# A change to a kernel

A Trainium2 kernel in raw Bass. Each change is traced through the code before it is run; then its result is given, and at the end why.

## The inputs

From the reference program:

~~~python
D_MODEL = 1024
BATCH = 1
SEQ = 256
DEPTH = 2
CHUNK = 64
N_MIXERS = 2
N_CONV_LAYERS = (DEPTH + 1) // 2
N_MLA_LAYERS = DEPTH // 2
D_FF = 2816
FFN_RES_WEIGHT = 0.5
CONV_WIDTH = 31
N_HEADS = 8
QK_NOPE = 128
QK_ROPE = 64
V_HEAD = 128
Q_LORA = 512
KV_LORA = 256
ROPE_THETA = 10000.0
Q_BLOCK = 128
RMS_EPS = 1e-6
POS_OFFSET_MAX = 65536
DEPTH_2 = 1
GRID_W = 64
CTX_LEN = 256
HG_HEADS = 4
HG_DK = 128
HG_DV = 128
HG_KEY = HG_HEADS * HG_DK
HG_VAL = HG_HEADS * HG_DV
HG_CHUNK = 64
ATT_HEADS = 8
ATT_KV_HEADS = 2
ATT_HEAD_DIM = 64
ATT_GROUPS = ATT_HEADS // ATT_KV_HEADS
ATT_Q = ATT_HEADS * ATT_HEAD_DIM
ATT_KV = ATT_KV_HEADS * ATT_HEAD_DIM
ROPE_AXIS_DIM = ATT_HEAD_DIM // 2
N_EXPERTS = 16
EC_CAPACITY_FACTOR = 2
EXPERT_FF = 1024
IN_SPLITS = (HG_KEY, HG_KEY, HG_KEY, HG_VAL, HG_VAL, ATT_Q, ATT_KV, ATT_KV, D_MODEL, D_MODEL)
IN_COLS = 3 * HG_KEY + 2 * HG_VAL + ATT_Q + 2 * ATT_KV + 2 * D_MODEL
N_MOD = 6
NORM_EPS = 1e-6
_drawn_inputs = setup_inputs
def setup_inputs(seed=0):
    out = dict(first_inputs(seed))
    for name, value in second_inputs(seed + 1).items():
        if name != "x":
            out[name + "_2"] = value
    return out
def setup_inputs(seed=0):
    import zlib
    import numpy as np
    out = dict(_drawn_inputs(seed))
    spreads = {}
    factors = {'ffn_norm1': 4.048,
     'mix_norm': 3.57,
     'ffn_norm2': 4.658,
     'conv_norm': 3.602,
     'mla_q_norm': 8.0,
     'mla_kv_norm': 8.0,
     'ctx_2': 4.542,
     'b_mod_2': 3.941,
     'norm2_g_2': 3.02,
     'hg_norm_g_2': 4.694,
     'q_norm_g_2': 8.0,
     'k_norm_g_2': 8.0}
    for name, (base, spread) in spreads.items():
        noise = np.random.default_rng([zlib.crc32(name.encode()), seed]).standard_normal(out[name].shape)
        drawn = base * np.exp(spread * noise) if base else spread * noise
        out[name] = __import__('jax').numpy.asarray(drawn.astype(out[name].dtype))
    for name, factor in factors.items():
        out[name] = (out[name] * factor).astype(out[name].dtype)
    return out
~~~

## The kernel

This version passes the check below. Parts that the changes do not touch are left out, as marked.

~~~python
from contextlib import ExitStack
import numpy as np
import concourse.bass as bass
from concourse import mybir
F32 = mybir.dt.float32
F32R = mybir.dt.float32r
I32 = mybir.dt.int32
U8 = mybir.dt.uint8
BF16 = mybir.dt.bfloat16
ALU = mybir.AluOpType
ACT = mybir.ActivationFunctionType
AX_X = mybir.AxisListType.X
P = 128
D = 1024
KD = D // P
T = 256
TT = T // P
FF = 2816
EPS = 1e-6
SLOTS = 6
SLOT = 2048
FF_CHUNK = 256
FF_STEPS = FF // FF_CHUNK
CONV_W = 31
# ... lines 25 to 31 stand in the diff
CHUNK = 64
N_MOD = 6
HG_HEADS = 4
ATT_HEADS, ATT_HD, ATT_KV = 8, 64, 2
ATT_SCALE = ATT_HD ** -0.5
EXPERTS, CAP, EFF = 16, 32, 1024
LEVELS = [64, 32, 16, 8, 4, 2, 1]
ROUND_WIDE, ROUND_DIAG = len(LEVELS), len(LEVELS) + 1
ROUNDS = len(LEVELS) + 2
STREAM = [("ffn0", 33), ("pw1", 8), ("mod_conv", 10), ("pw2", 4), ("mod_gap", 2), ("ffn1", 33), ("ffn2", 33),
          ("mod_mla", 2), ("mla_a", 4), ("mod_latent", 2), ("uq", 4), ("ukv", 2), ("mod_rope", 2), ("mla_o", 4),
          ("ffn3", 33), ("mod_final", 2), ("w_in", 25), ("branch", 4), ("w_out", 4), ("experts", 12 * EXPERTS)]
FIRST = {}
_at = 0
for _name, _n in STREAM:
    FIRST[_name] = _at
    _at += _n
FOUR_FROM = FIRST["mod_final"]
PLACE = [n % SLOTS if n < FOUR_FROM else (n - FOUR_FROM) % 4 for n in range(FIRST["experts"])]
# ... lines 51 to 54 left out
HALF_BUFS = 4
# ... lines 56 to 61 left out
X_PIECES = {"ffn0": 4, "pw1": 4, "pw2": 4, "ffn1": 4, "ffn2": 4, "mla": 4, "mla_q": 1, "mla_kv": 1, "ffn3": 4}
X_BEFORE = {name: sum(list(X_PIECES.values())[:i]) for i, name in enumerate(X_PIECES)}
NORMS = ("ffn0", "conv_in", "conv_out", "context", "ffn1", "ffn2", "mla", "mla_q", "mla_kv", "ffn3", "tokens", "final1")
NORM = {name: i + 1 for i, name in enumerate(NORMS)}
SQ_PIECES = {name: 4 if name in ("conv_out", "tokens") else 0 if name == "final1" else 1 for name in NORMS}
SQ_ALL = sum(SQ_PIECES.values())
SQ_BEFORE = {name: sum(SQ_PIECES[m] for m in NORMS[:i]) for i, name in enumerate(NORMS)}
# ... lines 69 to 81 left out
MLA_PREVIOUS = {("mla_a", 2): ("mla_a", 0), ("mla_a", 3): ("mla_a", 1), ("uq", 2): ("uq", 0), ("uq", 3): ("uq", 1),
# ... lines 83 to 98 left out
def constant_table():
# ... lines 100 to 132 left out
    at = 0
# ... lines 134 to 149 left out
def build(nc, x, positions, ffn_norm1, ffn1_w1, ffn1_w3, ffn1_w2, mix_norm, ffn_norm2, ffn2_w1, ffn2_w3, ffn2_w2,
# ... lines 151 to 162 left out
    with ExitStack() as ctx:
# ... lines 164 to 166 left out
        def sem(name):
            if name not in sems:
                sems[name] = ctx.enter_context(nc.semaphore(name))
            return sems[name]
        ps = ctx.enter_context(nc.psum_tensor("banks", [P, 8, 512], F32))
        def banks(first, n):
            return ps[:, first:first + n, :].rearrange("p b c -> p (b c)")
# ... lines 174 to 179 left out
        squares = sb("squares", [P, KD, 2 * T])
        roots_at = -(-nc.sbuf_base // 32) * 32
        roots = sb("roots", [P, 4 * T])
        std, rstd = roots[:, 0:2 * T], roots[:, 2 * T:4 * T]
# ... lines 184 to 209 left out
        zero_w = sb("zero_w", [P, 512], BF16)
# ... lines 211 to 218 left out
        LOW = (ARENA - HALF_BUFS * SLOT - 2 * KD * T - 8 * T) // 8 * 8
        def split_tensor(name, shape, first):
            return nc.alloc_sbuf_tensor_at(name, shape, F32R, offset=arena_at + 4 * first)
        w_split = split_tensor("w_split", [P, HALF_BUFS, 2, SLOT // 2], LOW)
        x_split = split_tensor("x_split", [P, 2, KD, T], LOW + HALF_BUFS * SLOT)
# ... lines 224 to 227 left out
        ident, ones = const("ident"), const("ones")
# ... lines 229 to 245 left out
        PAD = CONV_W - 1
        WIDE = T + CONV_W - 3
        conv_in, glu_sig = r1.take(6, PAD + T + 1), r1.take(2, 2 * T)
        shifted_1, shifted_2 = r1.take(2, 4, WIDE), r1.take(2, 4, WIDE)
        cond_pad = r1.take(KD, 32)
        mod_rows = gated[:, 0, :].rearrange("p (r c) -> p r c", r=2)
        conv_acc = xn[:, :, T:2 * T]
# ... lines 253 to 282 left out
        mla_x = split_tensor("mla_x", [P, 2, KD, T], 12 * T)
# ... lines 284 to 306 left out
        def mla_hi(name, j, o):
            hi = mla_room(name, j)
# ... lines 309 to 321 left out
        x_hi = nc.alloc_sbuf_tensor_at("x_hi", [P, KD, 2 * T], F32R, offset=ring_at + 4 * 4 * SLOT)
# ... lines 323 to 326 left out
        def w_hi(s):
            if s in (14, 16, 18, 20):
                return x_hi[:, :, 0:T]
            own = 0 if s < 12 and s % 2 == 1 or s == 13 else 1
# ... lines 331 to 365 left out
        GROUP = 4
# ... lines 367 to 395 left out
        half_done = sem("half_done")
# ... lines 397 to 401 left out
        def wait_done(eng, n, more=0):
            if n in HALF:
                eng.wait_ge(half_done, HALF[n] + 2 + more)
# ... lines 405 to 439 left out
        def _(sp):
# ... lines 441 to 452 left out
            def rows_in(names):
                for name, rows, row, a in names:
                    src = as_rows(a)
                    sp.dma_start(rows[row:row + src.shape[0], :], src
                                 ).then_inc(sem("first_gains_in" if row < ROWS_FIRST and rows is rows_a else "rows_in"), 16)
# ... lines 458 to 513 left out
            def mod_chunk(c):
                for half in range(2):
                    n = MOD_SLOT[c] + half
                    load(n, w_mod_2[0].rearrange("(k p) c -> p k c", p=P)[:, 4 * half:4 * half + 4, 512 * c:512 * c + 512],
                         slot(n).rearrange("p (k c) -> p k c", k=4))
# ... lines 519 to 526 left out
                    sp.dma_start(shifted[p][32 * first:32 * first + 32].rearrange("p a g t -> p (a g) t"),
                                 kept[p - 1].rearrange("c a g t -> c (a g) t")[:, :, first:first + WIDE]
                                 ).then_inc(sem(f"pair_shifted_{p}"), 16)
            mod_chunk(0)
            mod_chunk(1)
            keep_pair(1)
            shift_pair(1)
            mod_chunk(2)
# ... lines 535 to 542 stand in the diff
            mod_chunk(5)
            ffn(1)
            ffn(2)
            mod_chunk(6)
            for j in range(4):
                cols(FIRST["mla_a"] + j, mla_w_a[0], 256 * j, 256 if j < 3 else ROPE, KD)
            mod_chunk(7)
            for j in range(4):
# ... lines 551 to 553 left out
            mod_chunk(8)
# ... lines 555 to 557 left out
            mod_chunk(9)
# ... lines 559 to 621 left out
        def _(pe):
            mm = pe.matmul
            def done(ins):
                ins.then_inc(slot_free, 1)
            def wait_split(n, o, more_slots=0):
                if o == 0:
                    pe.wait_ge(sem("half_split"), HALF[n] // 2 + 1 + more_slots)
                else:
                    pe.wait_ge(slot_free, n + 1 + more_slots)
            def mm3(out_, n, o, k, moving, start, stop, **kw):
                hi, lo = half_part(n, o, 0)[:, k, :], half_part(n, o, 1)[:, k, :]
                mm(out_, hi, moving(0), start=start, stop=False, **kw)
                mm(out_, hi, moving(1), start=False, stop=False, **kw)
                return mm(out_, lo, moving(0), start=False, stop=stop, **kw)
            def wait_x(name, pieces=None):
                pe.wait_ge(sem("x_split_ready"), X_BEFORE[name] + (pieces or X_PIECES[name]))
# ... lines 638 to 653 left out
            def sum_squares(m, k_tiles, n, bank, first=0, weights=None, at=0):
                per = k_tiles // SQ_PIECES[m]
                for i in range(k_tiles):
                    if i % per == 0:
                        pe.wait_ge(sem("squares_ready"), SQ_BEFORE[m] + i // per + 1)
                    w = ones[:, 0:P] if weights is None else weights[:, i:i + 1].to_broadcast([P, P])
                    last = mm(ps[:, bank, 0:n], w, squares[:, first + i, at:at + n],
                              start=(i == 0), stop=(i == k_tiles - 1))
                last.then_inc(sem("sumsq_ready"), 1)
# ... lines 663 to 665 left out
            x_in = xn[:, :, T:2 * T]
            def ffn(f):
                n0 = FIRST[f"ffn{f}"]
                steps = FF_STEPS * f
                def norm_sums():
# ... lines 671 to 673 left out
                    last.then_inc(sem("sumsq_ready"), 1)
                def clear(b):
                    if f > 0:
                        pe.wait_ge(sem("h_updated"), 4 * (UPDATES[f] - 1) + b + 1)
                    mm(banks(b, 1), zero_w[:, 0:P], zero_w[:, :], start=True, stop=False, skip_group_check=True)
                def up(n, bank, more, first=False, between=None):
                    for o in range(2):
# ... lines 681 to 690 left out
                        last.then_inc(half_done, 1)
                def down(n, c, more_slot, more, final=False):
                    pe.wait_ge(sem("hid_split_ready"), steps + c + 1 + more)
                    for o in range(2):
# ... lines 695 to 701 left out
                        last.then_inc(half_done, 1)
# ... lines 703 to 710 left out
                up(n0 + 1, 6, 0, between=norm_sums if f == 0 else None)
                pe.wait_ge(sem("std_ready"), NORM[f"ffn{f}"])
                if f == 1:
                    pe.wait_ge(sem("mod_copied"), 6)
                with pe.Fori(0, FF_STEPS // 2) as i:
                    for j in range(2):
                        n = n0 + 2 + 3 * j
                        b = 4 + (1 + j) % 2
                        up(n, b, 6 * i)
# ... lines 720 to 734 stand in the diff
                    wait_full(pe, n)
                    per = half_cols // P
                    for o in range(per):
                        tile = j * per + o
                        for k in range(k_tiles):
                            if halves is not None and tile == 0 and k % 4 == 0:
                                pe.wait_ge(sem(halves), k // 4 + 1)
# ... lines 742 to 748 left out
            pe.transpose(ps[:, 5, 0:N_ROWS_B], rows_b, ident[0:N_ROWS_B, 0:N_ROWS_B])
            pe.transpose(ps[:, 5, N_ROWS_B:N_ROWS_B + N_ROWS_A], rows_a, ident[0:N_ROWS_A, 0:N_ROWS_A])
            for k in range(KD):
                last = pe.transpose(ps[:, 6, k * CONV_W:(k + 1) * CONV_W], rows_dw[:, k * P:k * P + P],
                                    ident[0:CONV_W, 0:CONV_W])
            last.then_inc(sem("pe_mark"), 1)
            for j in range(KD):
# ... lines 756 to 764 stand in the diff
                    wait_full(pe, n)
                    for j in range(4):
                        last = mm(ps[32 * j:32 * j + 32, bank, :], cond[:, 4 * half + j, :],
                                  slot(n)[:, 512 * j:512 * j + 512], start=(half == 0), stop=(half == 1))
                    done(last)
            def turn_mod(c, rows, bank, column):
                pe.wait_ge(sem("mod_copied"), c + 1)
                for b in range(4):
                    last = mm(ps[:, bank, column + 2 * b:column + 2 * b + 2], rows[:, c % 2, P * b:P * b + P],
                              const("cond_sel"), start=True, stop=True)
                last.then_inc(sem("mod_turned"), 1)
            def taps(pair):
                pe.wait_ge(sem(f"pair_shifted_{pair}"), 4 * 16)
                for a in range(2):
                    j = 2 * pair + a
                    pe.wait_ge(sem("taps_spread"), j - 1)
                    for m in range(8):
                        for g in range(4):
                            last = mm(ps[32 * g:32 * g + 32, PAIR_BANK[pair], a * T:a * T + T],
                                      tap_room(j)[:, g, 32 * m:32 * m + 32], shifted[pair][:, a, g, 4 * m:4 * m + T],
                                      start=(m == 0), stop=(m == 7))
                last.then_inc(sem("pe_mark"), 1)
            def early_mod(c):
                if c >= 2:
                    pe.wait_ge(sem("mod_copied"), c - 1)
                mod_product(c, cond_pad, 5 + c % 2)
                if c >= 1:
                    turn_mod(c - 1, mod_rows, 4, T + 8 * (c - 1))
            pe.wait_ge(sem("cond_ready"), 1)
            early_mod(0)
            taps(1)
            early_mod(1)
            pe.wait_ge(sem("root_applied"), KD // 2)
            taps(2)
            early_mod(2)
            pe.wait_ge(sem("taps_copied"), 2)
            pe.wait_ge(sem("ctx_in"), 16)
            for k in range(KD):
                for t in range(TT):
                    last = pe.transpose(ps[:, k // 2, (k % 2) * T + t * P:(k % 2) * T + t * P + P],
# ... lines 805 to 820 stand in the diff
            pe.wait_ge(sem("mod_ready"), 2)
            mod_product(5, cond_pad, 5)
            ffn(1)
            ffn(2)
            def wait_part(name, j, o):
                pe.wait_ge(sem("w_rest_ready"), MLA_BEFORE[name, j] + o + 1)
            def mla_norm_sums():
                pe.wait_ge(sem("squares_added"), 4)
                for k in range(2):
                    last = mm(ps[:, 4, 0:T], ones[:, 0:P], squares[:, k, 0:T], start=(k == 0), stop=(k == 1))
                last.then_inc(sem("sumsq_ready"), 1)
            mod_product(6, cond_late, 5)
            for j in range(3):
                hi, lo = mla_room("mla_a", j), mla_place("mla_a", j, ring_r)
# ... lines 835 to 852 left out
            hi, lo = mla_hi("mla_a", 3, 0), mla_place("mla_a", 3, ring_r)
# ... lines 854 to 863 left out
            for j in range(4):
# ... lines 865 to 869 left out
                hi, lo = mla_room("uq", j), mla_place("uq", j, ring_r)
# ... lines 871 to 885 left out
            for j in range(2):
                hi, lo = mla_room("ukv", j), mla_place("ukv", j, ring_r)
# ... lines 888 to 941 left out
            def mla_product(j, o, first, end):
                wait_part("mla_o", j, o)
                hi, lo = mla_room("mla_o", j), mla_place("mla_o", j, ring_r)
# ... lines 945 to 988 left out
            def project(step):
# ... lines 990 to 1007 left out
                if name == "i":
                    wait_rest(s, 1)
                    lo = w_rest[:, PLACE[n], :, :]
# ... lines 1011 to 1021 left out
                for o in {"ak": (0,), "av": (1,)}.get(name, (0, 1)):
# ... lines 1023 to 1025 left out
                    for k in range(KD):
                        if step == 1 and o == 0 and k == 4:
                            pe.wait_ge(sem("x_parts"), 4)
                        hi, lo = w_hi_half(s, o)[:, k, :], w_lo_half(s, o)[:, k, :]
# ... lines 1030 to 1036 left out
            for step in range(EARLY):
# ... lines 1038 to 1040 left out
                if step == 2:
# ... lines 1042 to 1044 left out
                    last.then_inc(sem("sumsq_ready"), 1)
                if step == ROUND_AT - 1:
                    pe.wait_ge(sem("std_ready"), NORM["final1"])
# ... lines 1048 to 1175 left out
            def routed(first):
                for k in range(first, first + 4):
                    g = 32 * (k % 4)
                    if k % 2 == 0:
                        pe.wait_ge(sem("h_updated"), 4 * 6 + k // 2 + 1 + (k == KD - 2))
# ... lines 1181 to 1199 left out
            pe.wait_ge(sem("h_updated"), 4 * 6 + 3)
# ... lines 1201 to 1204 left out
            for a in range(2):
                pe.wait_ge(sem("squares_ready"), SQ_ALL + 4 + a)
# ... lines 1207 to 1228 left out
            pe.wait_ge(sem("std_ready"), len(NORMS) + 1)
# ... lines 1230 to 1265 left out
            def expert(e):
                group, own = e // GROUP, slice((e % GROUP) * CAP, (e % GROUP) * CAP + CAP)
# ... lines 1268 to 1299 left out
                for k in range(4):
                    for half in range(2):
                        own = ident.rearrange("p (j half s) -> p half j s", half=2, s=CAP)[:, half, :, :]
# ... lines 1303 to 1328 left out
        def _(act):
            fn = act.activation
            act.wait_ge(sem("gains_ready"), 1)
            def square(src, first, n):
                k_tiles = src.shape[1]
                fn(squares[:, first:first + k_tiles, 0:n], src, ACT.Square).then_inc(sem("squares_ready"), 1)
            def square_pieces(before):
                fn(small[:, 28:29], eps_col[:, 0:1], ACT.Sqrt)
                for piece in range(4):
                    act.wait_ge(sem("h_updated"), before + piece + 1)
                    square(h[:, 2 * piece:2 * piece + 2, :], 2 * piece, T)
            def root(m, bank, dim, region=0, n=T, eps=eps_col):
                act.wait_ge(sem("sumsq_ready"), NORM[m])
                fn(std[:, region:region + n], ps[:, bank, 0:n], ACT.Sqrt, bias=eps[:, 0:1],
                   scale=1.0 / dim).then_inc(sem("std_ready"), 1)
            x_in = xn[:, :, T:2 * T]
            def split_hi(n, o, columns=True, more_halves=0, more_full=0):
                q = HALF[n] + o
                if q >= HALF_BUFS:
                    act.wait_ge(half_done, q - HALF_BUFS + 1 + more_halves)
# ... lines 1349 to 1354 left out
            def mod_copy(c, rows, bank):
                wait_done(act, MOD_SLOT[c] + 1)
                if c >= 2 and c != 6:
                    act.wait_ge(sem("mod_turned"), c - 1)
                fn(rows[:, c % 2, :], ps[:, bank, :], ACT.Copy).then_inc(sem("mod_copied"), 1)
            def start_products(n0, gain, updates, norm, bank):
                if n0 not in (FIRST["ffn0"], FIRST["ffn1"]):
                    split_hi_slot(n0)
                if n0 == FIRST["ffn1"]:
                    wait_done(act, FIRST["pw2"] + 3)
                elif n0 - 1 in HALF:
                    wait_done(act, n0 - 2)
                for k in range(KD):
# ... lines 1368 to 1373 left out
                    elif k % 2 == 0:
                        act.wait_ge(sem("h_updated"), 4 * (updates - 1) + k // 2 + 1)
                    src = x_banks[:, k, :] if n0 == FIRST["ffn0"] else h[:, k, :]
                    ins = fn(x_split[:, 0, k, :], src, ACT.Copy, scale=gain[:, k:k + 1])
                    if k % 2 == 1:
                        ins.then_inc(sem("x_hi"), 1)
# ... lines 1380 to 1419 left out
            def gains(name, layer):
                return vec_a[:, ROWS_A[name] + KD * layer:ROWS_A[name] + KD * layer + KD]
            def shift(m, c, half, row=0):
                for k in range(KD):
                    if k % 2 == 0:
                        act.wait_ge(sem("piece_normed"), NORM_PIECES[m] + k // 2 + 1)
                    o = xn[:, k, half * T:half * T + T]
                    ins = fn(o, o, ACT.Identity, bias=mod[:, row + k, c:c + 1])
                    if k % 2 == 1:
                        ins.then_inc(sem("modulated"), 1)
# ... lines 1430 to 1442 left out
            for i in range(KD // 2):
                if 0 < i < KD // 2 - 1:
                    split_hi_slot(FIRST["pw1"] + 2 * i + 2)
                    split_hi_slot(FIRST["pw1"] + 2 * i + 3)
                act.wait_ge(sem("glu_gate_scaled"), i + 1)
                fn(glu_sig[:, i % 2, :], glu_sig[:, i % 2, :], ACT.Sigmoid).then_inc(sem("glu_sig_ready"), 1)
            def take_taps(pair):
                act.wait_ge(sem("pe_mark"), PE_MARK[f"taps_summed_{pair}"])
                fn(conv_acc[:, 2 * pair:2 * pair + 2, :], ps[:, PAIR_BANK[pair], :].rearrange("p (a t) -> p a t", t=T),
                   ACT.Copy).then_inc(sem("taps_copied"), 1)
            def square_pair(pair):
                if pair > 0:
                    act.wait_ge(sem("taps_copied"), pair)
                square(conv_acc[:, 2 * pair:2 * pair + 2, :], 2 * pair, T)
            mod_copy(0, mod_rows, 5)
            fn(small[:, 28:29], eps_col[:, 0:1], ACT.Sqrt)
            take_taps(1)
            square_pair(1)
            mod_copy(1, mod_rows, 6)
# ... lines 1462 to 1484 stand in the diff
            split_hi_slot(FIRST["pw2"] + 3)
            act.wait_ge(sem("floor_logits"), 1)
            fn(lb_tmp[:, 0:2], lb_tmp[:, 0:2], ACT.Exp).then_inc(sem("floor_exp"), 1)
            split_hi_slot(FIRST["ffn1"])
            shift("context", 1, 0)
            fn(cond_late, cond_pad, ACT.Copy)
            ffn(1, gains("ffn_norm2", 0))
            ffn(2, gains("ffn_norm1", 1))
            def mla_weights(name, j, parts=(0, 1)):
                if 0 in parts:
                    if (name, j) in MLA_PREVIOUS:
                        before, i = MLA_PREVIOUS[name, j]
                        wait_done(act, FIRST[before] + i)
# ... lines 1498 to 1504 left out
            for k in range(KD):
                if k % 2 == 0:
                    act.wait_ge(sem("h_updated"), 4 * 3 + k // 2 + 1)
                ins = fn(mla_x[:, 0, k, :], h[:, k, :], ACT.Copy, scale=gains("mix_norm", 1)[:, k:k + 1])
                if k % 2 == 1:
                    ins.then_inc(sem("x_hi"), 1)
# ... lines 1511 to 1521 left out
            fn(lat_hi[:, 0:4, :], latent_n[:, 0:4, :], ACT.Copy).then_inc(sem("x_hi"), 1)
# ... lines 1523 to 1527 left out
            fn(lat_hi[:, 4:6, :], latent_n[:, 4:6, :], ACT.Copy).then_inc(sem("x_hi"), 1)
# ... lines 1529 to 1535 left out
            def take_keys(j):
                wait_done(act, FIRST["ukv"] + j)
                fn(k_nope[:, 4 * j:4 * j + 4, :].rearrange("p a t -> p (a t)"), banks(UKV_KEYS, 2), ACT.Copy)
                for t in range(TT):
                    ins = fn(v_tok[:, t, 4 * j:4 * j + 4, :].rearrange("p a v -> p (a v)"), ps[:, UKV_VALUES[j][t], :], ACT.Copy)
                ins.then_inc(sem("ukv_taken"), 1)
# ... lines 1542 to 1592 left out
            for g in range(4):
                act.wait_ge(sem("modulated"), SHIFTED["tokens"] + g + 1)
                fn(x_hi[:, 2 * g:2 * g + 2, T:2 * T], x_in[:, 2 * g:2 * g + 2, :], ACT.Copy).then_inc(sem("x_rounded"), 1)
            for g in range(2):
                fn(x_hi[:, 4 * g:4 * g + 4, 0:T], xn[:, 4 * g:4 * g + 4, 0:T], ACT.Copy).then_inc(sem("x_rounded"), 1)
# ... lines 1598 to 1663 left out
            fn(key_dec_t.rearrange("p d s c -> p (d s c)"), banks(0, 4), ACT.Copy).then_inc(sem("key_dec_t_ready"), 1)
            act.wait_ge(sem("pe_mark"), PE_MARK["att_sumsq"])
            fn(att_rinv, banks(4, 4), ACT.Ln, bias=eps_col[:, 0:1], scale=1.0 / ATT_HD).then_inc(sem("att_log"), 1)
# ... lines 1667 to 1669 left out
            fn(state0.rearrange("p d h v -> p (d h v)"), banks(2, 2), ACT.Copy).then_inc(sem("state_ready"), 1)
# ... lines 1671 to 1677 left out
            fn(o_sq.rearrange("p a t -> p (a t)"), banks(2, 2), ACT.Square).then_inc(sem("hg_sq_ready"), 1)
# ... lines 1679 to 1681 left out
            fn(o_flat, banks(0, 2), ACT.Ln, bias=eps_col[:, 0:1], scale=1.0 / P).then_inc(sem("hg_log"), 1)
# ... lines 1683 to 1710 left out
            fn(o_att.rearrange("p a t -> p (a t)"), banks(4, 2), ACT.Copy).then_inc(sem("o_att_ready"), 1)
            fn(small[:, 28:29], eps_col[:, 0:1], ACT.Sqrt)
            for piece in range(3):
                act.wait_ge(sem("h_updated"), 4 * 6 + piece + 1)
                fn(h_sq[:, piece, :, :], h[:, 2 * piece:2 * piece + 2, :], ACT.Square).then_inc(sem("squares_ready"), 1)
            for a in range(2):
                act.wait_ge(sem("h_updated"), 4 * 7 + a)
                fn(h_sq[:, 3, a, :], h[:, KD - 2 + a, :], ACT.Square).then_inc(sem("squares_ready"), 1)
            act.wait_ge(sem("pe_mark"), PE_MARK["rows_summed"])
            fn(h_root.unsqueeze(2), ps[:, 5:7, 0:1], ACT.Sqrt, bias=eps_col[:, 0:1], scale=1.0 / D
               ).then_inc(sem("std_ready"), 1)
# ... lines 1722 to 1725 left out
            for t in range(TT):
                act.wait_ge(sem("h_seeded"), t + 1)
                fn(tok[:, t, :], banks(2 * t, 2), ACT.Copy, scale=h_rinv[:, t:t + 1]).then_inc(sem("rows_copied"), 1)
# ... lines 1729 to 1739 left out
            for j in range(4):
                act.wait_ge(sem("x_exp_product"), j + 1)
                for k in (2 * j, 2 * j + 1):
                    ins = modulated_rows(k, ps[:, 5 + j % 2, (k % 2) * P:(k % 2) * P + P])
                ins.then_inc(sem("x_exp_taken"), 1)
            spread_of(0)
            for e in range(EXPERTS):
# ... lines 1747 to 1752 left out
                if e % GROUP == GROUP - 1 and not final:
                    group = e // GROUP + 1
                    for k in range(KD):
                        if k % 4 == 0:
                            act.wait_ge(sem("x_exp_product"), 4 + 2 * (group - 1) + k // 4 + 1)
                        ins = modulated_rows(k, ps[:, 4 + k // 4, (k % 4) * P:(k % 4) * P + P])
                        if k % 4 == 3:
                            ins.then_inc(sem("x_exp_taken"), 1)
# ... lines 1761 to 1772 left out
        def _(dve):
            steps = [0]
            def step(ins):
                ins.then_inc(sem("dve_step"), 1)
                steps[0] += 1
            def settle():
                dve.wait_ge(sem("dve_step"), steps[0])
            x_in = xn[:, :, T:2 * T]
            dve.memset(zero_w[:, :], 0.0).then_inc(sem("zero_set"), 1)
            dve.memset(cond_pad, 0.0)
# ... lines 1783 to 1787 left out
            def root(m, region=0):
                dve.wait_ge(sem("std_ready"), NORM[m])
                dve.reciprocal(rstd[:, region:region + T], std[:, region:region + T]).then_inc(sem("rstd_ready"), 1)
                dve.wait_ge(sem("rstd_ready"), NORM[m])
            def normed(m, dst, src, gain, region=0, rooted=False):
                if not rooted:
                    root(m, region)
                k_tiles = dst.shape[1]
                for k in range(k_tiles):
                    last = dve.scalar_tensor_tensor(dst[:, k, :], src[:, k, :], gain[:, k:k + 1],
                                                    rstd[:, region:region + T], ALU.mult, ALU.mult)
                    if m in NORM_PIECES and k % 2 == 1:
# ... lines 1800 to 1811 stand in the diff
                    dve.wait_ge(slot_free, n)
                ins = dve.tensor_tensor(half_part(n, o, 1), half_slot(n, o, columns), half_part(n, o, 0).bitcast(F32),
                                        ALU.subtract)
                ins.then_inc(sem("half_split") if o == 0 else slot_free, 1)
            def split_lo_slot(n, columns=True):
                for o in range(2):
                    split_lo(n, o, columns)
            def gains(name, layer=0):
                return vec_a[:, ROWS_A[name] + KD * layer:ROWS_A[name] + KD * layer + KD]
            def update(factor, after, slots=None, f=None, los_last=False, rows=x_split):
                def lo(piece):
                    dve.wait_ge(sem("x_hi"), X_BEFORE[after[0]] + piece + 1)
                    for k in (2 * piece, 2 * piece + 1):
                        ins = dve.scalar_tensor_tensor(rows[:, 1, k, :], h[:, k, :], after[1][:, k:k + 1],
                                                       rows[:, 0, k, :].bitcast(F32), ALU.mult, ALU.subtract)
                    ins.then_inc(sem("x_split_ready"), 1)
                for piece in range(4):
                    if factor is not None:
                        if slots is not None:
# ... lines 1831 to 1836 left out
                        dve.scalar_tensor_tensor(hp, ps[:, piece, :], factor, hp, ALU.mult, ALU.add
                                                 ).then_inc(sem("h_updated"), 1)
# ... lines 1839 to 1843 left out
            def mla_weights(name, j, parts=(0, 1)):
                for o in parts[:MLA_PARTS[name, j]]:
                    dve.wait_ge(sem("w_hi_ready"), MLA_BEFORE[name, j] + o + 1)
                    dve.tensor_tensor(mla_part(mla_place(name, j, ring_r), name, j, o),
                                      mla_part(mla_place(name, j, ring), name, j, o), mla_hi(name, j, o).bitcast(F32),
                                      ALU.subtract).then_inc(sem("w_rest_ready"), 1)
            def ffn(f, after_slot=None, after=None, rows=x_split):
# ... lines 1851 to 1853 left out
                dve.wait_ge(sem("squares_ready"), SQ_BEFORE[f"ffn{f}"] + 1)
# ... lines 1855 to 1894 left out
                split_lo(n0 + 32, 1, columns=False)
# ... lines 1896 to 1898 left out
                elif after_slot is not None:
                    split_lo_slot(after_slot)
                update(0.5, after, f=f, rows=rows)
            dve.wait_ge(sem("gains_ready"), 1)
            for piece in range(4):
                if piece == 2:
                    split_lo(FIRST["ffn0"], 0)
                dve.wait_ge(sem("x_hi"), X_BEFORE["ffn0"] + piece + 1)
                for k in (2 * piece, 2 * piece + 1):
                    ins = dve.scalar_tensor_tensor(x_split[:, 1, k, :], x_banks[:, k, :], gains("ffn_norm1", 0)[:, k:k + 1],
                                                   x_split[:, 0, k, :].bitcast(F32), ALU.mult, ALU.subtract)
                ins.then_inc(sem("x_split_ready"), 1)
            split_lo(FIRST["ffn0"], 1)
            for piece in range(4):
                dve.tensor_copy(h[:, 2 * piece:2 * piece + 2, :], x_banks[:, 2 * piece:2 * piece + 2, :]
# ... lines 1914 to 1920 stand in the diff
            step(dve.tensor_copy(vec_a[:, ROWS_FIRST:N_ROWS_A], ps[:, 5, N_ROWS_B + ROWS_FIRST:N_ROWS_B + N_ROWS_A]))
            dve.tensor_copy(w_dw_room[:, 0:2 * CONV_W], ps[:, 6, 0:2 * CONV_W]
                            ).then_inc(sem("vectors_ready"), 1)
            dve.wait_ge(sem("small_in"), 16 * 7)
            step(dve.tensor_copy(mask[:, :, :], mask_in))
            settle()
            step(dve.memset(conv_in[:, :, 0:PAD], 0.0))
            step(dve.memset(conv_in[:, :, PAD + T:PAD + T + 1], 0.0))
            split_lo_slot(FIRST["pw1"] + 2)
            split_lo_slot(FIRST["pw1"] + 3)
            tap_done = {}
            def glu_scale(pair):
                wait_done(dve, FIRST["pw1"] + 2 * pair + 1)
                scale = rstd[:, 0:T].unsqueeze(1).to_broadcast([P, 2, T])
                dve.tensor_tensor(glu_sig[:, pair % 2, :].rearrange("p (a t) -> p a t", t=T),
                                  ps[:, (2 * pair + 1) % 4, :].rearrange("p (a t) -> p a t", t=T), scale, ALU.mult
                                  ).then_inc(sem("glu_gate_scaled"), 1)
                if pair == 3:
                    dve.wait_ge(sem("pair_kept"), 4 * 16)
                dve.tensor_tensor(conv_pair(pair)[:, :, PAD:PAD + T],
                                  ps[:, (2 * pair) % 4, :].rearrange("p (a t) -> p a t", t=T), scale, ALU.mult
                                  ).then_inc(sem("root_applied"), 1)
            def glu(pair):
                dve.wait_ge(sem("root_applied"), pair + 1)
                dve.wait_ge(sem("glu_sig_ready"), pair + 1)
                u = conv_pair(pair)[:, :, PAD:PAD + T]
                dve.tensor_tensor(u, u, glu_sig[:, pair % 2, :].rearrange("p (a t) -> p a t", t=T), ALU.mult
                                  ).then_inc(sem("glu_ready"), 1)
# ... lines 1949 to 1956 left out
            def taps(*runs):
                for i in range(max(last - first for j, first, last in runs)):
                    for j, first, last in runs:
                        w = first + i
                        if w >= last:
                            continue
                        u, acc = conv_pair(0)[:, j, w:w + T], conv_acc[:, j, :]
                        if w == 0:
                            dve.wait_ge(sem("vectors_ready"), 1)
                            dve.wait_ge(sem("glu_ready"), j // 2 + 1)
                            settle()
                            step(dve.tensor_scalar(acc, u, w_dw[:, j, 0:1], None, ALU.mult))
                            tap_done[j] = steps[0]
                            continue
                        dve.wait_ge(sem("dve_step"), tap_done[j])
                        ins = dve.scalar_tensor_tensor(acc, u, w_dw[:, j, w:w + 1], acc, ALU.mult, ALU.add)
                        if w < CONV_W - 1:
                            step(ins)
                            tap_done[j] = steps[0]
                        else:
                            ins.then_inc(sem("conv_done"), 1)
            glu_scale(0)
            split_lo_slot(FIRST["pw1"] + 4)
            glu(0)
            taps((0, 0, 4), (1, 0, 4))
            split_lo_slot(FIRST["pw1"] + 5)
            glu_scale(1)
            taps((0, 4, 6), (1, 4, 6))
            glu(1)
# ... lines 1986 to 2009 stand in the diff
            split_lo_slot(FIRST["pw2"] + 3)
            r = ROWS_B["hg_lb_logits_2"]
            lg = vec_b[:, r:r + 16].rearrange("p (d l h) -> p l d h", d=2, l=2)
            a, b, m = (lb_tmp[:, i] for i in range(3))
            step(dve.tensor_tensor(m, lg[:, 0], lg[:, 1], ALU.max))
            settle()
            step(dve.tensor_tensor(row_gain, gains("final_norm"), gains("final_norm"), ALU.mult))
            step(dve.tensor_tensor(a, lg[:, 0], m, ALU.subtract))
            dve.tensor_tensor(b, lg[:, 1], m, ALU.subtract).then_inc(sem("floor_logits"), 1)
            dve.wait_ge(sem("floor_exp"), 1)
            step(dve.tensor_tensor(m, a, b, ALU.add))
            settle()
            step(dve.reciprocal(m, m))
            settle()
            step(dve.tensor_tensor(floor[:, 0], a, m, ALU.mult))
            settle()
            step(dve.tensor_scalar(floor[:, 1], floor[:, 0], -1.0, 1.0, ALU.mult, ALU.add))
            def mod_take(first, n, bank, column):
                dve.wait_ge(sem("mod_turned"), first + n)
# ... lines 2029 to 2049 left out
            dve.tensor_scalar(row_gain, row_gain, EPS, None, ALU.add).then_inc(sem("row_gain_ready"), 1)
            mla_weights("mla_a", 1)
            dve.wait_ge(sem("squares_ready"), SQ_BEFORE["mla"] + 1)
# ... lines 2053 to 2064 left out
            def latent_rest(name, first, end):
                dve.wait_ge(sem("x_hi"), X_BEFORE[name] + 1)
                dve.tensor_tensor(lat_lo[:, first:end, :], latent_n[:, first:end, :], lat_hi[:, first:end, :].bitcast(F32),
                                  ALU.subtract).then_inc(sem("x_split_ready"), 1)
# ... lines 2069 to 2117 left out
            dve.tensor_tensor(rope_a[:, 0:4, :], rope_a[:, 0:4, :], rope_b[:, 0:4, :], ALU.add).then_inc(sem("rope_ready"), 1)
# ... lines 2119 to 2159 left out
            dve.wait_ge(sem("h_updated"), 4 * 6)
# ... lines 2161 to 2183 left out
            dve.wait_ge(sem("mod_turned"), MOD_CHUNKS - 2)
            step(dve.memset(tok[:, :, :].rearrange("p t d -> p (t d)"), 0.0))
            own = squares[:, :, 0:T]
            step(dve.tensor_tensor(own[:, 0:4], own[:, 0:4], own[:, 4:8], ALU.add))
            settle()
            dve.tensor_tensor(own[:, 0:2], own[:, 0:2], own[:, 2:4], ALU.add).then_inc(sem("squares_added"), 1)
# ... lines 2190 to 2234 left out
            def decayed(r_):
# ... lines 2236 to 2247 left out
                kf_l, _ = halves(key_f[:, :, T:2 * T], h_)
                _, kb_r = halves(key_b[:, :, T:2 * T], h_)
# ... lines 2250 to 2284 left out
            dve.tensor_tensor(q_dec[:, 1], pre_x[:, 1, :, T:T + 1].to_broadcast([P, HG_HEADS, T]), pre_x[:, 1, :, 0:T],
                              ALU.subtract).then_inc(sem("end_ready"), 1)
# ... lines 2287 to 2320 left out
            dve.tensor_tensor(att_kr[:, :, T:2 * T], rot[:, 4:6, :], sq[:, 4:6, :], ALU.add).then_inc(sem("att_ready"), 1)
# ... lines 2322 to 2349 left out
            for br, gate in ((0, gate_a), (1, gate_b)):
                for j in range(2):
# ... lines 2352 to 2355 left out
                    if br == 1:
                        dve.wait_ge(sem("branch_taken"), 2 + j + 1)
                        m = merged[:, 4 * j:4 * j + 4, :]
                        dve.tensor_tensor(m, m, o, ALU.add).then_inc(sem("merged_ready"), 1)
            for k in range(KD):
# ... lines 2361 to 2364 left out
                if k % 2 == 1 or k == KD - 2:
                    last.then_inc(sem("h_updated"), 1)
                if k == 5:
                    dve.wait_ge(sem("squares_ready"), SQ_ALL + 2)
                    step(dve.tensor_tensor(h_sq[:, 0, :, :], h_sq[:, 0, :, :], h_sq[:, 1, :, :], ALU.add))
                    settle()
                    dve.wait_ge(sem("squares_ready"), SQ_ALL + 3)
# ... lines 2372 to 2375 left out
            dve.wait_ge(sem("std_ready"), len(NORMS) + 1)
# ... lines 2377 to 2409 left out
            def picked(group):
                iota = const("iota").unsqueeze(1).to_broadcast([P, GROUP, CAP])
                for t in range(TT):
                    own = slot_tok[:, t, GROUP * group:GROUP * group + GROUP].unsqueeze(2).to_broadcast([P, GROUP, CAP])
# ... lines 2414 to 2461 left out
~~~

## The check

Each version is built for the chip and then run in the instruction-level simulator with its race detector on. The run must end, and the outputs must be finite and agree with the reference within bounds. A version can fail by a data race, a semaphore race, a deadlock, NaN or inf, wrong values, a read of memory that it has not written, or a refusal by the build. The simulator fills memory that was never written with NaN and refuses most reads of bytes that still belong to an earlier tile.

## Change 1, to the kernel above

~~~diff
--- before.py
+++ after.py
@@ -25,7 +25,6 @@
 MLA_HEADS, NOPE, ROPE, VH = 8, 128, 64, 128
 Q_LORA, KV_LORA = 512, 256
 UKV_KEYS, UKV_VALUES, ROPE_BANK = 2, ((4, 0), (4, 7)), 5
-KEEP_WARM = 4
 BEGUN = 5
 MLA_SCALE = (NOPE + ROPE) ** -0.5
 MASKED = -1e30
@@ -535,8 +534,8 @@
             keep_pair(2)
             shift_pair(2)
             keep_pair(3)
+            mod_chunk(3)
             shift_pair(3)
-            mod_chunk(3)
             mod_chunk(4)
             for j in range(4):
                 cols(FIRST["pw2"] + j, conv_w_pw2[0], 256 * j, 256, KD)
@@ -720,15 +719,31 @@
                         up(n + 1, b + 2, 6 * i)
                         down(n + 2, j, 6 * i, 2 * i)
                 down(n0 + 32, FF_STEPS - 1, 0, 0, final=True)
-            def split_product(n, bank, first=None):
+            def split_product(n, bank, between=None):
                 for o in range(2):
+                    if o == 1 and between is not None:
+                        between()
                     wait_split(n, o)
                     for k in range(KD):
-                        if first is not None and o == 0 and k % 2 == 0:
-                            wait_x(first, k // 2 + 1)
                         last = mm3(ps[:, bank, o * T:o * T + T], n, o, k, lambda part: x_split[:, part, k, :],
                                    start=(k == 0), stop=(k == KD - 1))
                     last.then_inc(half_done, 1)
+            def first_product(n, bank, name):
+                for o in range(2):
+                    wait_split(n, o)
+                for k in range(KD):
+                    if k % 2 == 0:
+                        wait_x(name, k // 2 + 1)
+                    for o in range(2):
+                        last = mm3(ps[:, bank, o * T:o * T + T], n, o, k, lambda part: x_split[:, part, k, :],
+                                   start=(k == 0), stop=(k == KD - 1), skip_group_check=True)
+                        if k == KD - 1:
+                            last.then_inc(half_done, 1)
+            def added_sums(count, bank, at=0):
+                pe.wait_ge(sem("conv_added"), count)
+                for k in range(2):
+                    last = mm(ps[:, bank, 0:T], ones[:, 0:P], squares[:, k, at:at + T], start=(k == 0), stop=(k == 1))
+                last.then_inc(sem("sumsq_ready"), 1)
             def square_product(name, n_slots, src, bank0=0, k_tiles=KD, half_cols=256, halves=None):
                 for j in range(n_slots):
                     n = FIRST[name] + j
@@ -756,9 +771,10 @@
                 n = FIRST["pw1"] + j
                 if j >= 4 and j % 2 == 0:
                     pe.wait_ge(sem("root_applied"), j // 2 - 1)
-                split_product(n, j % 4, first="pw1" if j == 0 else None)
                 if j == 0:
-                    sum_squares("conv_in", KD, T, 4)
+                    first_product(n, j % 4, "pw1")
+                else:
+                    split_product(n, j % 4, between=(lambda: added_sums(1, 4)) if j == 1 else None)
             def mod_product(c, cond, bank):
                 for half in range(2):
                     n = MOD_SLOT[c] + half
@@ -805,16 +821,20 @@
                                         tok[:, t, k * P:k * P + P], ident)
             last.then_inc(sem("pe_mark"), 1)
             taps(3)
-            early_mod(3)
-            pe.wait_ge(sem("squares_ready"), SQ_BEFORE["context"] + 1)
-            sum_squares("conv_out", KD, T, 7)
-            early_mod(4)
-            sum_squares("context", KD, T, 4, at=T)
-            pe.wait_ge(sem("mod_copied"), 5)
-            for _ in range(KEEP_WARM):
-                mm(banks(5, 1), zero_w[:, 0:P], zero_w[:, :], start=True, stop=True)
+            pe.wait_ge(sem("mod_copied"), 2)
+            mod_product(3, cond_pad, 6)
+            pe.wait_ge(sem("taps_copied"), 3)
+            added_sums(2, 7)
+            turn_mod(2, mod_rows, 4, T + 16)
+            pe.wait_ge(sem("mod_copied"), 3)
+            mod_product(4, cond_pad, 5)
+            added_sums(3, 4, at=T)
+            turn_mod(3, mod_rows, 4, T + 24)
             for j in range(4):
-                split_product(FIRST["pw2"] + j, j, first="pw2" if j == 0 else None)
+                if j == 0:
+                    first_product(FIRST["pw2"], 0, "pw2")
+                else:
+                    split_product(FIRST["pw2"] + j, j)
                 if j == 1:
                     pe.wait_ge(sem("std_ready"), NORM["context"])
                     turn_mod(MOD_EARLY - 1, mod_rows, 4, T + 8 * (MOD_EARLY - 1))
@@ -1462,23 +1482,23 @@
             take_taps(2)
             square_pair(2)
             mod_copy(2, mod_rows, 5)
+            act.wait_ge(sem("conv_done"), 2)
+            square_pair(0)
             act.wait_ge(sem("pe_mark"), PE_MARK["ctx_turned"])
             ctx_rows = banks(0, 4).rearrange("p (k t) -> p k t", t=T)
             fn(xn[:, :, 0:T], ctx_rows, ACT.Copy).then_inc(sem("ctx_copied"), 1)
             fn(squares[:, :, T:2 * T], ctx_rows, ACT.Square).then_inc(sem("squares_ready"), 1)
-            act.wait_ge(sem("conv_done"), 2)
-            square_pair(0)
             take_taps(3)
             square_pair(3)
+            root("conv_out", 7, D)
+            mod_copy(3, mod_rows, 6)
             split_hi_slot(FIRST["pw2"])
-            mod_copy(3, mod_rows, 6)
-            root("conv_out", 7, D)
-            mod_copy(4, mod_rows, 5)
             for g in range(4):
                 act.wait_ge(sem("piece_normed"), NORM_PIECES["conv_out"] + g + 1)
                 x_g = x_in[:, 2 * g:2 * g + 2, :]
                 fn(x_split[:, 0, 2 * g:2 * g + 2, :], x_g, ACT.Silu)
                 fn(x_g, x_g, ACT.Silu).then_inc(sem("x_hi"), 1)
+            mod_copy(4, mod_rows, 5)
             root("context", 4, D, region=T)
             split_hi_slot(FIRST["pw2"] + 1)
             split_hi_slot(FIRST["pw2"] + 2)
@@ -1800,12 +1820,15 @@
                         last.then_inc(sem("piece_normed"), 1)
                 if m not in NORM_PIECES:
                     last.then_inc(sem("xn_ready"), 1)
-            def x_lo(name):
-                for g in range(4):
-                    dve.wait_ge(sem("x_hi"), X_BEFORE[name] + g + 1)
-                    hi, lo = (x_split[:, part, 2 * g:2 * g + 2, :] for part in range(2))
-                    dve.tensor_tensor(lo, x_in[:, 2 * g:2 * g + 2, :], hi.bitcast(F32), ALU.subtract
-                                      ).then_inc(sem("x_split_ready"), 1)
+            def x_lo(name, g):
+                dve.wait_ge(sem("x_hi"), X_BEFORE[name] + g + 1)
+                hi, lo = (x_split[:, part, 2 * g:2 * g + 2, :] for part in range(2))
+                dve.tensor_tensor(lo, x_in[:, 2 * g:2 * g + 2, :], hi.bitcast(F32), ALU.subtract
+                                  ).then_inc(sem("x_split_ready"), 1)
+            def add_squares(own):
+                step(dve.tensor_tensor(own[:, 0:4], own[:, 0:4], own[:, 4:8], ALU.add))
+                settle()
+                dve.tensor_tensor(own[:, 0:2], own[:, 0:2], own[:, 2:4], ALU.add).then_inc(sem("conv_added"), 1)
             def split_lo(n, o, columns=True, more_halves=0):
                 dve.wait_ge(sem("half_hi"), HALF[n] + o + 1 + more_halves)
                 if o == 1 and n >= 1 and n - 1 not in HALF:
@@ -1914,7 +1937,10 @@
                                 ).then_inc(sem("h_loaded"), 1)
             ffn(0, after_slot=FIRST["pw1"], after=("pw1", gains("mix_norm", 0)))
             dve.wait_ge(sem("h_updated"), 4 * 1)
-            split_lo_slot(FIRST["pw1"] + 1)
+            split_lo(FIRST["pw1"] + 1, 0)
+            dve.wait_ge(sem("squares_ready"), SQ_BEFORE["conv_in"] + 1)
+            add_squares(squares[:, :, 0:T])
+            split_lo(FIRST["pw1"] + 1, 1)
             root("conv_in")
             dve.wait_ge(sem("pe_mark"), PE_MARK["rows_turned"])
             step(dve.tensor_copy(vec_b[:, :], ps[:, 5, 0:N_ROWS_B]))
@@ -1986,24 +2012,41 @@
             spread_taps(2)
             spread_taps(3)
             split_lo_slot(FIRST["pw1"] + 6)
-            taps((0, 6, 9), (1, 6, 9))
-            split_lo_slot(FIRST["pw1"] + 7)
+            glu_scale(2)
+            split_lo(FIRST["pw1"] + 7, 0)
+            glu(2)
+            split_lo(FIRST["pw1"] + 7, 1)
             spread_taps(4)
-            glu_scale(2)
-            taps((0, 9, 11), (1, 9, 11))
-            glu(2)
             spread_taps(5)
-            taps((0, 11, 16), (1, 11, 16))
+            taps((0, 6, 10), (1, 6, 10))
             glu_scale(3)
-            taps((0, 16, 18), (1, 16, 18))
+            taps((0, 10, 11), (1, 10, 11))
             glu(3)
             spread_taps(6)
             spread_taps(7)
-            taps((0, 18, CONV_W), (1, 18, CONV_W))
-            split_lo_slot(FIRST["pw2"])
-            dve.wait_ge(sem("taps_copied"), 3)
-            normed("conv_out", x_in, conv_acc, gains("conv_norm"))
-            x_lo("pw2")
+            taps((0, 11, CONV_W), (1, 11, CONV_W))
+            before = SQ_BEFORE["conv_out"]
+            dve.wait_ge(sem("squares_ready"), before + 3)
+            step(dve.tensor_tensor(squares[:, 2:4, 0:T], squares[:, 2:4, 0:T], squares[:, 4:6, 0:T], ALU.add))
+            settle()
+            step(dve.tensor_tensor(squares[:, 0:2, 0:T], squares[:, 0:2, 0:T], squares[:, 2:4, 0:T], ALU.add))
+            settle()
+            dve.wait_ge(sem("squares_ready"), before + 5)
+            dve.tensor_tensor(squares[:, 0:2, 0:T], squares[:, 0:2, 0:T], squares[:, 6:8, 0:T], ALU.add
+                              ).then_inc(sem("conv_added"), 1)
+            add_squares(squares[:, :, T:2 * T])
+            split_lo(FIRST["pw2"], 0)
+            root("conv_out")
+            for g in range(4):
+                for k in (2 * g, 2 * g + 1):
+                    ins = dve.scalar_tensor_tensor(x_in[:, k, :], conv_acc[:, k, :], gains("conv_norm")[:, k:k + 1],
+                                                   rstd[:, 0:T], ALU.mult, ALU.mult)
+                ins.then_inc(sem("piece_normed"), 1)
+                if g == 0:
+                    split_lo(FIRST["pw2"], 1)
+                else:
+                    x_lo("pw2", g - 1)
+            x_lo("pw2", 3)
             split_lo_slot(FIRST["pw2"] + 1)
             root("context", T)
             split_lo_slot(FIRST["pw2"] + 2)
~~~

### Trace

1. The diff, hunk by hunk.
 - `KEEP_WARM` is removed.
 - SP: `mod_chunk(3)` moves ahead of `shift_pair(3)`.
 - PE: `split_product` gets `between`. New `first_product` accumulates both halves of a slot into `ps[:, bank, 0:512]`. New `added_sums` reads `squares[:, 0:2]` after a wait on `conv_added`.
 - PE pw1: slot 0 uses `first_product` on bank 0; the conv_in sum moves between the halves of slot 1, into bank 4.
 - PE conv tail: mod products 3 and 4 (banks 6, 5), sums into banks 7 and 4, the warm matmuls go, and pw2 slot 0 uses `first_product` on bank 0.
 - ACT: `square_pair(0)` comes before the context copy, and root, `mod_copy` and splits are reordered.
 - DVE: `x_lo` per piece, `add_squares`, conv_in addition, reordered GLU, new conv_out tree and inlined normalisation.

2. SP. pw1 takes stream slots 33 to 40 and mod_conv 41 to 50, so chunk 3 is slots 47 and 48. With six ring places they replace slots 41 and 42, which belong to chunk 0. Does chunk 3 now block the shift that `taps(3)` needs? `early_mod(0)` stands before every `taps` call on PE, so those places free without pair 3. The body of `load` is left out; on this reading no cycle appears.

3. Counts on `squares_ready`. `SQ_BEFORE` gives conv_in 1, conv_out 2, context 6, ffn1 7. ACT now issues pair 1 (3), pair 2 (4), pair 0 (5), context (6), pair 3 (7). DVE waits `before + 3` = 5, then adds 4:6 into 2:4 and 2:4 into 0:2, with `settle()` after each. It waits `before + 5` = 7 before adding 6:8 and the context squares. Every square is written before it is read.

4. Could the ACT squares overwrite bytes still read for conv_in? `square_pair(1)` follows `take_taps(1)`, which waits for `taps_summed_1`. PE raises that after pw1, hence after `added_sums(1, 4)`, which waited for the DVE additions. The Trainium skill's TensorE page says matmuls start and complete in program order, so the chain holds for regions 2:4 and 0:2.

5. `sumsq_ready`: conv_in reaches 2, `added_sums(2, 7)` 3, `added_sums(3, 4, at=T)` 4, matching `NORM`. `conv_added` has three increments from one DVE stream: 1, 2, 3. The one at 2 comes after `square_pair(3)`. No other increment can meet these waits.

6. The removed `dve.wait_ge(sem("taps_copied"), 3)`: who now orders `conv_acc` pair 3 before DVE reads it? `square_pair(3)` itself waits for `taps_copied` 3, and DVE waits for the seventh square. `root("conv_out")` adds the `std_ready` wait. The in-place write of `x_in` also comes after all squares have read it, so this is ordered.

7. Mod chunks. Product 3 writes bank 6 after `mod_copied` 2, meaning chunk 1 has been copied out of bank 6. Product 4 writes bank 5 after `mod_copied` 3, meaning chunk 2 has left bank 5. `mod_copy(3)` needs `mod_turned` 2, supplied by `early_mod(2)`. `mod_copy(4)` needs 3, supplied by `turn_mod(2)` after `added_sums(2, 7)`. `turn_mod(3)` needs `mod_copied` 4, and ACT reaches `mod_copy(3)` after a root whose sum PE has already issued. No cycle.

8. pw2 slot 0. `split_lo(FIRST["pw2"], 1)` waits for `slot_free` n because slot n-1 is a mod slot. PE has issued products 3 and 4 without needing that split. DVE publishes piece 0 of the normalisation before this split, and ACT has already issued the split's high part. PE needs only `slot_free` n + 1 and then the pieces. It runs through.

9. GLU order. `glu_scale(2)` needs pw1 slots 4 and 5. Slot 4 needs `root_applied` 1, given by `glu_scale(0)`. ACT splits slots 6 and 7 before it waits for gate 3, so `split_lo(FIRST["pw1"] + 7, 0)` and `glu(2)` are served. `glu_scale(3)` reads banks 3 and 2 after slots 6 and 7, whose `root_applied` wait of 2 is met by then. The tap ranges are 0-4, 4-6, 6-10, 10-11, 11-31: each of the 31 taps once. The body of `spread_taps` is left out.

10. `first_product`, bank 0, first trip. With k = 0 and o = 0, `mm3` issues three matmuls into columns 0:256, the first with `start=True`. Its partial sum, call it A0, is hi·x_hi + hi·x_lo + lo·x_hi for k = 0, and the written-bits of columns 0:256 are set. Then o = 1, still k = 0, issues into columns 256:512 of the same bank and the same 128 partitions, again with `start=(k == 0)`, so true.

11. Does that second start touch columns 0:256? The Trainium skill's PSUM page says a first matmul clears the bits, not the data, over the whole 2 KiB bank on each quadrant it writes. Both halves have 128 output partitions: 256 slot columns are split in two. All four quadrants are shared, so the bits of columns 0:256 are now clear while A0 remains as data.

12. Trip k = 1, o = 0: `start=False`. The bits are clear, so the first matmul, hi·x_hi, overwrites A0 and sets the bits; the next two add. For o = 1 the bits of columns 256:512 are still set, so it adds correctly. Middle trip k = 4: both halves have set bits and add. Last trip k = 7: columns 0:256 hold A1 + ... + A7, columns 256:512 hold all eight terms. A0 is lost, one eighth of a 1024-long contraction.

13. Could something protect the first group? The old `split_product` finished o = 0 before opening o = 1, so a cleared bit did no harm to finished data. In `ffn`, `clear(b)` issues one start over a whole bank of zeros; nothing like it precedes `first_product`. Both halves carry their own start, and `skip_group_check=True` only removes the group check. The interleaved groups in `taps` lie on different quadrants (`32 * g`), which is a different case. The loss stands on every schedule.

14. Reach of the loss. pw1 slot 0 gives the first 128 channels of the GLU value for pair 0 in columns 0:256 of bank 0. pw2 slot 0 loses k = 0 for the first 128 output channels added into `h`. Norm gains here are scaled by 3.57 and 3.602, so the missing 128-term part is not small. It stays finite, since written data replace written data, and flows into the later FFNs and the routing.

15. Weighing. The semaphore counts and traced buffer reuse close, and no NaN source appears, because every bank is written before it is read. The certain fault is the second `start=True` in `first_product`, met first in pw1 and again in pw2. The forecast is a run that ends with finite outputs that disagree with the reference.

Verdict before the run: it gives wrong values (chance of passing: 4 in 100).

### Result

The version failed with a data race.

~~~text
PsumBankConflict: PSUM bank conflict (core 0): Activation READ(banks) and the earlier PE WRITE(banks) both use PSUM bank 4, partitions 0-31, and nothing orders them: the earlier instruction is PE instruction #2283 and engine Activation is only synchronized with PE instructions through #2279.
Prior Instruction I-2039 :  PE Matmult out=[dt.float32@banks_set+2334:[[4096, 128], [1, 2]]] in=[dt.float32@consts_set+1328:[[1619, 128], [1, 2]], dt.float32@gated_set+896:[[2048, 128], [1, 128]]] start_tensor_calc=True stop_tensor_calc=True tile_size=(128, 128) tile_position=(0, 0)  update:S[mod_turned]++1
Current Instruction I-8643 : ACT Activation wait:S[sumsq_ready]>=4 out=[dt.float32@roots_set+256:[[1024, 128], [1, 256]]] in=[dt.float32@banks_set+2048:[[4096, 128], [1, 256]], dt.float32@eps_col_set:[[1, 128], [1, 1]], 0.0009765625, 0] func=ActivationFunctionType.Sqrt  update:S[std_ready]++1
~~~

## Trying a fix

Activation reads bank 4 in `root("context", 4, D, region=T)` under `sumsq_ready` >= 4. PE instruction #2283 writes that bank, offset 2334 = 2048 + 256 + 24 + 6: the last matmul of `turn_mod(3, mod_rows, 4, T + 24)`. The change issues it after `added_sums(3, 4, at=T)`, whose last matmul, likely #2279, raises `sumsq_ready` to 4. Disjoint columns still share a bank. Before the change chunk 3 was turned inside `early_mod(4)`, ahead of the context sum. A repair must put the turn under the awaited increment, so it swaps the two calls; another ACT wait would be a larger edit. The other printed turns precede that sum or wait for `std_ready`. Steps 10 to 13 hold a second fault: `first_product` restarts bank 0 for `o` = 1. One zero product opening the bank, as in `clear`, cures it.

~~~diff
--- before.py
+++ after.py
@@ -735,7 +735,9 @@
                     if k % 2 == 0:
                         wait_x(name, k // 2 + 1)
+                    if k == 0:
+                        mm(banks(bank, 1), zero_w[:, 0:P], zero_w[:, :], start=True, stop=False, skip_group_check=True)
                     for o in range(2):
                         last = mm3(ps[:, bank, o * T:o * T + T], n, o, k, lambda part: x_split[:, part, k, :],
-                                   start=(k == 0), stop=(k == KD - 1), skip_group_check=True)
+                                   start=False, stop=(k == KD - 1), skip_group_check=True)
                         if k == KD - 1:
                             last.then_inc(half_done, 1)
@@ -829,6 +831,6 @@
             pe.wait_ge(sem("mod_copied"), 3)
             mod_product(4, cond_pad, 5)
+            turn_mod(3, mod_rows, 4, T + 24)
             added_sums(3, 4, at=T)
-            turn_mod(3, mod_rows, 4, T + 24)
             for j in range(4):
                 if j == 0:
~~~

The fourth `sumsq_ready` increment now follows the turn of chunk 3. That turn waits for `mod_copied` 4, and ACT reaches `mod_copy(3)` once the conv_out sum is issued, so no cycle appears. The zero product stands after the first `wait_x`, when bank 0 has been read out, and both halves then add onto zeros. Counts stay the same. The risk left is a fault in left-out bodies or later code that the race hid. Chance of passing: 88 in 100.

The patched version passed the check.

The run bears out that the patched order is free of the reported race and gives agreeing outputs; it was not run on a chip. The race's fault is cured. Given up is the change's placing of the context sum before the turn: the sum now waits for `mod_copied` 4 as well. The two repairs were run only together, so the zero product was not proven needed on its own. The swap was not the only possible repair: a wait of ACT for `mod_turned` 4 before `root("context", 4, D, region=T)` would be one added line, so it would not be a larger edit, as the try says. It was not tried. No other printed place was shown to need mending.

## Why change 1 failed

The deciding rule is in the message and in the Trainium skill's PSUM page: two engines may not use one bank and quadrant at once, even at disjoint columns. Before the change, `early_mod(4)` contained the turn of chunk 3 and stood before the context sum. PE completes matmuls in order, so the awaited count covered it. ACT's `mod_copy(4, mod_rows, 5)` asks only for `mod_turned` 3, which the turn of chunk 2 supplies. On a chip the overlap can raise `PSUM_COLLISION` and corrupt the read; not run.

The trace in hindsight. Step 7 was incomplete. Its "No cycle" holds, but it tested `turn_mod(3)` only for its `mod_copied` 4 wait; step 5 only counted `sumsq_ready`. Neither asked what PE writes into bank 4 after that increment. The adjacent printed calls, both naming bank 4, together with the wait in `root`, showed the race.

Step 15's "semaphore counts and traced buffer reuse close" was therefore false as a claim of safety, and so was its forecast of a run that ends with finite outputs: the race stopped the run.

The fault of steps 10 to 13 is supported by the PSUM page. The failing run stopped at the race, so wrong values were never observed. The patched version does not have that fault: a zero matmul opens the bank once, after the first `wait_x`, and both halves use `start=False`.

To carry over. When matmuls are reordered around one that signals a PSUM read on another engine, list every later write to that bank in the quadrants read, at any column. For each, find either a wait that holds the write until the read is done, or a wait by which the reader comes after the write.
